# A change to a kernel

A Trainium2 kernel in raw Bass. Each change is traced through the code before it is run; then its result is given, and at the end why.

## The inputs

From the reference program:

~~~python
D_MODEL = 1024
BATCH = 1
SEQ = 256
DEPTH = 1
CHUNK = 64
Q_BLOCK = 128
DSA_HEADS = 8
DSA_HEAD_DIM = D_MODEL // DSA_HEADS
IDX_HEADS = 8
IDX_DIM = 64
IDX_TOPK_MAX = 256
GLA_HEADS = 4
GLA_DK = D_MODEL // 2 // GLA_HEADS
GLA_DV = D_MODEL // GLA_HEADS
GATE_RANK = 16
GATE_TAU = 16.0
N_EXPERTS = 32
TOP_K = 4
D_FF = D_MODEL
SWIGLU_LIMIT = 7.0
SWIGLU_ALPHA = 1.702
EXPERT_BLOCK = 128
EPS = 1e-6
IN_SIZES = (DSA_HEADS * DSA_HEAD_DIM, DSA_HEADS * DSA_HEAD_DIM, DSA_HEADS * DSA_HEAD_DIM,
            IDX_HEADS * IDX_DIM, IDX_DIM, IDX_HEADS,
            GLA_HEADS * GLA_DK, GLA_HEADS * GLA_DK, GLA_HEADS * GLA_DV, GLA_HEADS * GLA_DV,
            GATE_RANK, D_MODEL, D_MODEL)
IN_WIDTH = sum(IN_SIZES)
kernel_name = 'hybrid_dsa_gla_moe_adaln_block'
_drawn_inputs = setup_inputs
def setup_inputs(seed: int = 0) -> dict:
    key = jax.random.key(seed)
    ks = jax.random.split(key, 24)
    D = D_MODEL
    def nrm(k, shape, scale):
        return jax.random.normal(k, shape, jnp.float32) * scale
    return {
        'x': nrm(ks[0], (BATCH, SEQ, D), 1.0),
        'c': nrm(ks[1], (BATCH, D), 1.0),
        'w_ada': nrm(ks[2], (DEPTH, D, 6 * D), D ** -0.5),
        'b_ada': nrm(ks[3], (DEPTH, 6 * D), 0.02),
        'norm1_g': 1.0 + nrm(ks[4], (DEPTH, D), 0.02),
        'w_in': nrm(ks[5], (DEPTH, D, IN_WIDTH), D ** -0.5),
        'w_gate_lr': nrm(ks[6], (DEPTH, GATE_RANK, GLA_HEADS * GLA_DK), GATE_RANK ** -0.5),
        'b_gate': nrm(ks[7], (DEPTH, GLA_HEADS * GLA_DK), 0.1),
        'gla_norm_g': 1.0 + nrm(ks[8], (DEPTH, GLA_DV), 0.02),
        'w_branch_a': nrm(ks[9], (DEPTH, DSA_HEADS * DSA_HEAD_DIM, D), (DSA_HEADS * DSA_HEAD_DIM) ** -0.5),
        'w_branch_b': nrm(ks[10], (DEPTH, GLA_HEADS * GLA_DV, D), (GLA_HEADS * GLA_DV) ** -0.5),
        'w_out': nrm(ks[11], (DEPTH, D, D), D ** -0.5),
        'norm2_g': 1.0 + nrm(ks[12], (DEPTH, D), 0.02),
        'router_w': nrm(ks[13], (DEPTH, D, N_EXPERTS), D ** -0.5),
        'router_b': nrm(ks[14], (DEPTH, N_EXPERTS), 0.01),
        'w_gate_up': nrm(ks[15], (DEPTH, N_EXPERTS, D, 2 * D_FF), D ** -0.5),
        'b_gate_up': nrm(ks[16], (DEPTH, N_EXPERTS, 2 * D_FF), 0.02),
        'w_down': nrm(ks[17], (DEPTH, N_EXPERTS, D_FF, D), D_FF ** -0.5),
        'b_down': nrm(ks[18], (DEPTH, N_EXPERTS, D), 0.02),
        'final_g': 1.0 + nrm(ks[19], (D,), 0.02),
    }
def setup_inputs(seed=0):
    import zlib
    import numpy as np
    out = dict(_drawn_inputs(seed))
    spreads = {}
    factors = {'gla_norm_g': 3.889,
     'b_gate_up': 6.732,
     'b_down': 8.0,
     'final_g': 7.897,
     'router_b': 3.764}
    for name, (base, spread) in spreads.items():
        noise = np.random.default_rng([zlib.crc32(name.encode()), seed]).standard_normal(out[name].shape)
        drawn = base * np.exp(spread * noise) if base else spread * noise
        out[name] = __import__('jax').numpy.asarray(drawn.astype(out[name].dtype))
    for name, factor in factors.items():
        out[name] = (out[name] * factor).astype(out[name].dtype)
    return out
~~~

## The kernel

This version passes the check below. Parts that the changes do not touch are left out, as marked.

~~~python
import itertools
import math
from contextlib import ExitStack
import concourse.bass as bass
from concourse import mybir
F32 = mybir.dt.float32
I32 = mybir.dt.int32
BF16 = mybir.dt.bfloat16
ALU = mybir.AluOpType
ACT = mybir.ActivationFunctionType
AX = mybir.AxisListType
ds = bass.ds
P = 128
CHUNK = 64
# ... lines 15 to 25 left out
PLAN = (
# ... lines 27 to 34 left out
    + [("lg0", "V"), ("lg1", "V"), ("gb0", "V"), ("gb1", "V"), ("pt0", "A"), ("pt1", "A"), ("lg2", "V"), ("lg3", "V")]
    + [("ya0", "A"), ("ya1", "A"), ("lg4", "V"), ("lg5", "V"), ("gb2", "V"), ("gb3", "V")]
    + [(f"pt{i}", "A") for i in range(2, 6)] + [(f"o{i}", "V") for i in range(4)] + [("ya2", "A"), ("ya3", "A")]
    + [("ga0", "A"), ("ga1", "A"), ("ga2", "A"), ("ga3", "A"), ("ab0", "V")]
# ... lines 39 to 46 stand in the diff
FIRST = ["ada0", "ada1", "ada2", "colA", "xT0", "xT2", "ada3", "colB", "xT1", "xT3"]
TAKEN = [(name, TAKER[name]) for name in FIRST] + PLAN[10:]
OUT_COUNT = {name: 1 + sum(1 for _, w in TAKEN[:n] if w == who) for n, (name, who) in enumerate(TAKEN)}
PIECES = (
# ... lines 51 to 54 left out
    + [p for r, (kind, c) in enumerate((k, c) for k in ("ga", "gm", "wa", "wb") for c in range(2))
       for p in ((kind, c, f"{kind}{2 * c + 1}"), ("ada", 4 + r, f"sum{r}"))]
    + [("wo", 0, "wo1"), ("wo", 1, "wo3")]
)
PIECE_NO = {(kind, c): n for n, (kind, c, _) in enumerate(PIECES)}
def hybrid_block(nc, x, c, w_ada, b_ada, norm1_g, w_in, w_gate_lr, b_gate, gla_norm_g, w_branch_a, w_branch_b, w_out,
                 norm2_g, router_w, router_b, w_gate_up, b_gate_up, w_down, b_down, final_g, out):
    _, T, D = x.shape
    TT, KT = T // P, D // P
    H = D // P
    IH = 8
    GH = 4
    DV = D // GH
    NCH = T // CHUNK
    RANK = w_gate_lr.shape[1]
    E = w_gate_up.shape[1]
    MAXB = E + T * TOP_K // SLOTS
    NP2 = 4
    assert TT == 2 and KT == 8 and D // GH // 2 == P and w_gate_lr.shape[2] == GH * P and E == 32
    sizes = dict(qa=D, ka=D, va=D, qi=IH * IDX_DIM, ki=IDX_DIM, wi=IH, qb=GH * P, kb=GH * P, vb=D, gb=D, lr=RANK, ga=D, gm=D)
# ... lines 75 to 80 left out
    def piece_source(kind, i):
        w = {"ada": w_ada, "wa": w_branch_a, "wb": w_branch_b, "wo": w_out}.get(kind, w_in)
        return columns(w, col.get(kind, 0) + 512 * i, 512)
    with ExitStack() as ctx:
        KB = 1024
        base = 16512
        def sb(name, at_kb, shape, dt=F32):
            return nc.alloc_sbuf_tensor_at(name, shape, dt, offset=base + int(at_kb * KB))
        def sem(name):
            return ctx.enter_context(nc.semaphore(name))
        piece = [sb(f"piece{i}", 16 * i, [P, KT, 512]) for i in range(NP2)]
        gu_slot = [sb(f"gu_slot{j}", 8 * j, [P, 2048]) for j in range(8)]
        dn_slot = [sb(f"dn_slot{j}", 64 + 8 * j, [P, 2, D]) for j in range(4)]
        bd = sb("bd", 96, [E, D])
        bias3 = sb("bias3", 100, [3 * E, 2 * D], BF16)
        vb = sb("vb", 64, [P, TT, D])
# ... lines 97 to 101 left out
        S = [None, sb("S1", 72, [P, GH * DV]), sb("S2", 84, [P, GH * DV]), sb("S3", 92, [P, GH * DV])]
# ... lines 103 to 109 left out
        xs = sb("xs", 104, [P, TT, D])
        hT = sb("hT", 112, [P, KT, T])
        h2 = sb("h2", 112, [P, TT, D])
# ... lines 113 to 115 left out
        junk = sb("junk", 120, [P, D])
# ... lines 117 to 119 left out
        mergedT = sb("mergedT", 136, [P, KT, T])
# ... lines 121 to 127 left out
        h2T = sb("h2T", 160, [P, KT, T])
# ... lines 129 to 133 left out
        gt1 = sb("gt1", 168, [P, D])
        sc2g = sb("sc2g", 172, [P, D])
        sh2 = sb("sh2", 176, [P, D])
        gt2 = sb("gt2", 180, [P, D])
# ... lines 138 to 143 left out
        fgb = sb("fgb", 190, [P, D])
        ident = sb("ident", 194, [P, P])
        ones = sb("ones", 194.5, [P, P])
        inv32 = sb("inv32", 195, [P, P])
        stack = sb("stack", 197.0, [P, 32])
        before = sb("before", 195.5, [P, P])
        silc = sb("silc", 196, [P, KT, 32])
        gng = sb("gng", 200.75, [P, DV])
        wr = sb("wr", 201.75, [P, KT, E])
        rb = sb("rb", 202.75, [1, E])
# ... lines 154 to 176 left out
        sq = small("sq", [P, 8])
        sqe = small("sqe", [P, 8])
        root = small("root", [P, 8])
        rs = small("rs", [P, 8])
        rt_a = small("rt_a", [P, 8])
        rt_b = small("rt_b", [P, 8])
# ... lines 183 to 186 left out
        chosen = sb("chosen", 185.5, [P, TT, E])
        eexp = sb("eexp", 185.75, [P, TT, E])
        wts = sb("wts", 186, [P, TT, E])
        slot_id = sb("slot_id", 186.25, [P, TT, E])
# ... lines 191 to 193 left out
        cumx = sb("cumx", 187.25, [P, E])
        le = sb("le", 187.5, [MAXB + 1, E])
        eofc = sb("eofc", 187.75, [MAXB + 1, 1])
        eofw = sb("eofw", 177, [MAXB + 1, 3 * E])
# ... lines 198 to 204 stand in the diff
        table_w = small("table_w", [1, MAXB + 1], I32)
        table_used = small("table_used", [1, E], I32)
        table_n = small("table_n", [1, 1], I32)
        number = small("number", [P, 1])
        expert_no = small("expert_no", [3 * E, 1])
        of_block = small("of_block", [3 * E, MAXB + 1])
        primer = small("primer", [P, 14])
# ... lines 212 to 221 left out
        act_t = sb("act_t", 138, [P, 512])
        actT = sb("actT", 140, [P, 4, P])
        ysb = sb("ysb", 142, [P, 512])
        sel = sb("sel", 144, [P, TT, SLOTS])
        selw = sb("selw", 144.5, [P, TT, 2, SLOTS])
        selwT = sb("selwT", 145.5, [P, T])
        wT = sb("wT", 147, [E, T])
        esel = sb("esel", 148, [3 * E, SLOTS], BF16)
        final = sb("final", 0, [P, TT, D])
        junk2 = sb("junk2", 132, [P, D])
        bank = [ctx.enter_context(nc.psum_tensor(f"bank{i}", [P, 512], F32)) for i in range(8)]
        sum_bank = [[bank[6], bank[7]], [bank[4], bank[5]]]
        tile_full = sem("tile_full")
        out_act = sem("out_act")
# ... lines 236 to 251 left out
        merged_ready, x2_ready, x2ss_ready, x2var_ready, x2root_ready, h2_ready = (
            sem(n) for n in ("merged_ready", "x2_ready", "x2ss_ready", "x2var_ready", "x2root_ready", "h2_ready"))
        eofc_ready = sem("eofc_ready")
        rneg_ready, rexp_ready, chosen_ready, wts_ready, tables_ready = (
            sem(n) for n in ("rneg_ready", "rexp_ready", "chosen_ready", "wts_ready", "tables_ready"))
        gu_in = [sem(f"gu_in{j}") for j in range(8)]
        dn_in = [sem(f"dn_in{j}") for j in range(4)]
        bgu_in, bd_in = sem("bgu_in"), sem("bd_in")
        gu_used = [sem(f"gu_used{j}") for j in range(8)]
        dn_used = [sem(f"dn_used{j}") for j in range(3)]
# ... lines 262 to 265 left out
        selw_ready, selwT_full, selw_out = sem("selw_ready"), sem("selwT_full"), sem("selw_out")
        gu_full, gcl_ready, ucl_ready, sig_ready, gs_ready, act_ready = (
            sem(n) for n in ("gu_full", "gcl_ready", "ucl_ready", "sig_ready", "gs_ready", "act_ready"))
        actT_full, actT_out, y_full, y_out, sc_full, acc_out = (
            sem(n) for n in ("actT_full", "actT_out", "y_full", "y_out", "sc_full", "acc_out"))
# ... lines 271 to 274 left out
        def tile(name):
            return bank[NUMBER[name] % 8]
# ... lines 277 to 283 left out
        def wait_out(eng, name):
            eng.wait_ge(out_act if TAKER[name] == "A" else out_dve, OUT_COUNT[name])
        class Steps:
# ... lines 287 to 293 left out
            def settle(self):
                self.eng.wait_ge(*self.last)
        block = ctx.enter_context(nc.Block())
        @block.sync
        def _(sp):
            def load_expert_piece(e, j):
                if j < 8:
                    sp.dma_start(gu_slot[j][:], w_gate_up[0, e, j * P:(j + 1) * P, :] if isinstance(e, int) else
                                 w_gate_up[0, ds(e, 1), j * P:(j + 1) * P, :].rearrange("a p n -> p (a n)")).then_inc(gu_in[j], 16)
# ... lines 303 to 310 stand in the diff
                sp.dma_start(piece[n % NP2][:], piece_source(kind, i)).then_inc(piece_in[n % NP2], 16)
                if n == 3:
                    sp.dma_start(wsm[:, :, 0:96], columns(w_in, col["ki"], 96)).then_inc(wsm_in, 16)
                    sp.dma_start(wsm[:, :, 96:P], columns(w_in, col["lr"], 32)).then_inc(wsm_in, 16)
                if n == 4:
                    sp.dma_start(wgl[:], w_gate_lr[0]).then_inc(wgl_in, 16)
                if n == 7:
                    sp.dma_start(gng[:], gla_norm_g[0:1, :].to_broadcast([P, DV])).then_inc(late_in, 16)
                    sp.dma_start(wr[:], router_w[0].rearrange("(k p) n -> p k n", p=P)).then_inc(late_in, 16)
                    sp.dma_start(rb[:], router_b[0:1, :]).then_inc(late_in, 16)
                if kind in ("wa", "wb"):
                    wait_tile(sp, "o3")
                    load_expert_piece(0, 8 + 2 * (kind == "wb") + i)
            for j in range(8):
                user = [last for n, (_, _, last) in enumerate(PIECES) if n % NP2 == j // 2][-1]
                wait_read(sp, user)
                load_expert_piece(0, j)
            sp.wait_ge(tables_ready, 1)
            with sp.Fori(1, E) as e:
                free = sp.value_load(table_used[0:1, ds(e, 1)], min_val=1, max_val=MAXB + 1)
                for j in range(12):
                    here, used = (gu_in[j], gu_used[j]) if j < 8 else (dn_in[j - 8], (dn_used + [y_full])[j - 8])
                    sp.wait_ge(here, 16 * e)
                    sp.wait_ge(used, free)
                    load_expert_piece(e, j)
            for t in range(TT):
                sp.wait_ge(fin_ready, t + 1)
                sp.dma_start(out[0, t * P:(t + 1) * P, :], final[:, t, :]).then_inc(stored, 16)
            sp.wait_ge(stored, 16 * TT)
        @block.gpsimd
        def _(pool):
            step = Steps(pool, pool_step)
            step(nc.gpsimd.memset(ident[:], 0.0))
            step(nc.gpsimd.memset(ones[:], 1.0))
            step(nc.gpsimd.memset(inv32[:], 1.0 / 32))
            step(nc.gpsimd.memset(stack[:], 0.0))
            step(nc.gpsimd.iota(iota[:], [[1, SLOTS]], base=0, channel_multiplier=0, allow_small_or_imprecise_dtypes=True))
            step.settle()
            step(nc.gpsimd.affine_select(out=ident[:], in_=ident[:], compare_op=ALU.not_equal, fill=1.0, base=0,
                                         pattern=[[-1, P]], channel_multiplier=1))
            for q in range(4):
                v = stack[32 * q:32 * q + 32, :]
                step.settle()
                step(nc.gpsimd.affine_select(out=v, in_=v, compare_op=ALU.not_equal, fill=1.0, base=0,
                                             pattern=[[-1, 32]], channel_multiplier=1))
            step.settle()
            step(nc.gpsimd.affine_select(out=before[:], in_=ones[:], compare_op=ALU.is_gt, fill=0.0, base=0,
                                         pattern=[[1, P]], channel_multiplier=-1))
            step(nc.gpsimd.memset(reset[:], 1.0))
            step.settle()
# ... lines 361 to 367 left out
            pool.dma_start(sc2g[:], norm2_g[0:1, :].to_broadcast([P, D])).then_inc(g2_in, 16)
            for part, dst in ((2, gt1), (3, sh2), (5, gt2), (4, fgb)):
                pool.dma_start(dst[:], b_ada[0:1, part * D:(part + 1) * D].to_broadcast([P, D])).then_inc(brow_in, 16)
# ... lines 371 to 375 left out
            pool.dma_start(fgb[:], final_g.rearrange("(a n) -> a n", a=1).to_broadcast([P, D])).then_inc(fg_in, 16)
            step(nc.gpsimd.iota(steps8[:], [[SLOTS, T // SLOTS]], base=0, channel_multiplier=0,
                                allow_small_or_imprecise_dtypes=True))
            step.settle()
# ... lines 380 to 387 left out
        def _(act):
# ... lines 389 to 391 left out
            act.dma_start(param_rows[KT:3 * KT, :], b_ada[0, 0:2 * D].rearrange("(k p) -> k p", p=P)).then_inc(param_in, 16)
            act.dma_start(param_rows[3 * KT:4 * KT, :], norm1_g[0].rearrange("(k p) -> k p", p=P)).then_inc(param_in, 16)
            act.dma_start(param_rows[4 * KT:4 * KT + GH, :], b_gate[0].rearrange("(h p) -> h p", p=P)).then_inc(param_in, 16)
            act.dma_start(xs[:], x[0].rearrange("(t p) n -> p t n", p=P)).then_inc(x_in, 16)
            def take(name, *ops):
                wait_tile(act, name)
                for n, (o, i, f, kw) in enumerate(ops):
                    ins = A(o, i, f, **kw)
                    if n == len(ops) - 1:
                        step(ins, out_act)
                    else:
                        step(ins)
# ... lines 404 to 436 left out
            def take_rows(dst, kind, i):
                cc, t = divmod(i, TT)
# ... lines 439 to 456 left out
            for t in range(TT):
                take(f"kdT{t}", (kdt[:, t, :], tile(f"kdT{t}")[:], ACT.Copy, {}))
            take("AT", (AT[:], tile("AT")[:], ACT.Copy, {}))
# ... lines 460 to 465 left out
            def exps(g):
                n, w = (4, P) if g < 2 else (2, 2 * P)
                act.wait_ge(nmx_ready, g + 1)
                for j in range(n):
                    ins = A(prob[g % 4][:, j * w:(j + 1) * w], prob[g % 4][:, j * w:(j + 1) * w], ACT.Exp,
                            bias=nmx[:, 4 * g + j:4 * g + j + 1], accum_out=esum[:, 4 * g + j:4 * g + j + 1])
                    step(ins, exp_ready if j == n - 1 else None)
            def gate_sig(i):
                cc, t = divmod(i, TT)
                wait_tile(act, f"gb{i}")
                step(A(yb[:, t, 512 * cc:512 * cc + 512], tile(f"gb{i}")[:], ACT.Sigmoid), gsig_ready)
            def take_probT(g):
                if g >= 4:
                    wait_tile(act, f"ya{g - 4}")
                take(f"pt{g}", (probT[g % 4][:], tile(f"pt{g}")[:], ACT.Copy, {}))
            def take_ya(i):
                t, half = divmod(i, 2)
                take(f"ya{i}", (yaT[:, 4 * half:4 * half + 4, t * P:(t + 1) * P],
                                tile(f"ya{i}")[:].rearrange("p (h q) -> p h q", h=4), ACT.Copy, {}))
# ... lines 485 to 500 left out
            for i in range(4):
                wait_tile(act, f"o{i}")
                for j in range(2):
                    step(A(ojunk[:], tile(f"o{i}")[:, j * DV:(j + 1) * DV], ACT.Square,
                           accum_out=sq[:, 2 * i + j:2 * i + j + 1]), oss_ready)
                    step.settle()
            act.wait_ge(ovar_ready, 1)
            step(A(root[:], sqe[:], ACT.Sqrt), oroot_ready)
            take_ya(2)
            take_ya(3)
            def take_sig(dst, kind, i):
                take(f"{kind}{i}", (dst[:, 2 * i:2 * i + 2, :].rearrange("p a b -> p (a b)"), tile(f"{kind}{i}")[:], ACT.Sigmoid, {}))
            def take_T(dst, kind, i):
                t, half = divmod(i, 2)
                take(f"{kind}{i}", (dst[:, 4 * half:4 * half + 4, t * P:(t + 1) * P],
                                    tile(f"{kind}{i}")[:].rearrange("p (h q) -> p h q", h=4), ACT.Copy, {}))
# ... lines 517 to 520 left out
            for i in range(4):
                take_T(ybT, "yT", i)
            take_sig(gmT, "gm", 0)
            take_sig(gmT, "gm", 1)
# ... lines 525 to 542 stand in the diff
            act.wait_ge(gath_full, 1)
            step(A(gx[:], bank[6][:], ACT.Copy), gx_out)
            act.wait_ge(gxT_full, 1)
            step(A(xg[:].rearrange("p j s -> p (j s)"), bank[7][:], ACT.Copy), xg_out)
            take("wt", (wT[:], tile("wt")[0:E, 0:T], ACT.Copy, {}))
            act.wait_ge(tables_ready, 1)
            nb = act.value_load(table_n[0:1, 0:1], min_val=1, max_val=MAXB)
            with act.Fori(0, nb) as g:
# ... lines 551 to 553 left out
                A(sig[:], bank[0][:], ACT.Sigmoid, scale=ALPHA).then_inc(sig_ready, 1)
                act.wait_ge(gath_full, g2_)
                A(gx[:], bank[2][:], ACT.Copy).then_inc(gx_out, 1)
                act.wait_ge(actT_full, g1_)
                A(actT[:].rearrange("p c s -> p (c s)"), bank[4][:], ACT.Copy).then_inc(actT_out, 1)
                act.wait_ge(gxT_full, g2_)
                A(xg[:].rearrange("p j s -> p (j s)"), bank[3][:], ACT.Copy).then_inc(xg_out, 1)
                act.wait_ge(selwT_full, g1_)
                A(selwT[:], bank[1][:, 0:T], ACT.Copy).then_inc(selw_out, 1)
                act.wait_ge(y_full, g2_)
                A(ysb[:], bank[5][:], ACT.Copy).then_inc(y_out, 1)
            step(A(warm[:, 0:1], ident[:, 0:1], ACT.Sqrt))
            for t in range(TT):
                act.wait_ge(add_done, t + 1)
                step(A(junk2[:], xs[:, t, :], ACT.Square, accum_out=sq[:, t:t + 1]), fss_ready)
                step.settle()
            act.wait_ge(fvar_ready, 1)
            step(A(root[:, 0:TT], sqe[:, 0:TT], ACT.Sqrt), froot_ready)
        @block.vector
        def _(dve):
            V = nc.vector
            step = Steps(dve, dve_step)
            def chain(ins, signal=None):
                step(ins, signal)
                step.settle()
            def inverse_root(n, count, seen, var_ready, root_ready, first=0):
                c_ = slice(first, first + n)
                dve.wait_ge(*seen)
                chain(V.tensor_scalar(sqe[:, c_], sq[:, c_], 1.0 / count, EPS, ALU.mult, ALU.add), var_ready)
                dve.wait_ge(root_ready, 1 if n > 1 else first + 1)
                chain(V.reciprocal(rt_a[:, c_], root[:, c_]))
                chain(V.tensor_tensor(rt_b[:, c_], rt_a[:, c_], rt_a[:, c_], ALU.mult))
                chain(V.tensor_tensor(rt_b[:, c_], rt_b[:, c_], sqe[:, c_], ALU.mult))
                chain(V.tensor_scalar(rt_b[:, c_], rt_b[:, c_], -0.5, 1.5, ALU.mult, ALU.add))
                chain(V.tensor_tensor(rs[:, c_], rt_a[:, c_], rt_b[:, c_], ALU.mult))
            dve.wait_ge(csig_ready, 1)
            chain(V.tensor_tensor(csig[:], csig[:], ccol, ALU.mult))
            step(V.tensor_copy(silc[:], csig[:].unsqueeze(2).to_broadcast([P, KT, 32])), silc_ready)
            inverse_root(TT, D, (xss_ready, TT), xvar_ready, xroot_ready)
            for t in range(TT):
                step(V.tensor_scalar(xn[:, t, :], xs[:, t, :], rs[:, t:t + 1], None, ALU.mult), xn_ready)
# ... lines 595 to 599 left out
            def take_xT(i):
                t, half = divmod(i, 2)
# ... lines 602 to 637 left out
            for t in range(TT):
                first = 2 * t * CHUNK + CHUNK
# ... lines 640 to 679 left out
            def logits(g):
# ... lines 681 to 688 left out
                chain(V.scalar_tensor_tensor(L, tile(f"lg{g}")[:].rearrange("p (h s) -> p h s", h=n), float(P) ** -0.5,
                                             keep[t][:].unsqueeze(1).to_broadcast([P, n, w]), ALU.mult, ALU.add), out_dve)
                chain(V.tensor_reduce(mx[:, 4 * g:4 * g + n], L, AX.X, ALU.max))
                chain(V.tensor_scalar(nmx[:, 4 * g:4 * g + n], mx[:, 4 * g:4 * g + n], -1.0, None, ALU.mult), nmx_ready)
            def normalize(g):
                n, w = (4, P) if g < 2 else (2, T)
                dve.wait_ge(exp_ready, g + 1)
                chain(V.reciprocal(erec[:, 4 * g:4 * g + n], esum[:, 4 * g:4 * g + n]))
# ... lines 697 to 699 left out
            def gate(i):
                cc, t = divmod(i, TT)
                dst = yb[:, t, 512 * cc:512 * cc + 512]
# ... lines 703 to 705 left out
                step(V.tensor_tensor(dst, dst, gng[:].unsqueeze(1).to_broadcast([P, 2, DV]), ALU.mult))
# ... lines 707 to 723 left out
            inverse_root(8, DV, (oss_ready, 8), ovar_ready, oroot_ready)
            for i in range(4):
                t, half = divmod(i, 2)
# ... lines 727 to 734 left out
            def take_sum(r):
                cols_ = slice(512 * (r % 2), 512 * (r % 2) + 512)
                dst = (gt1, sh2, sc2g, gt2)[r // 2][:, cols_]
                wait_tile(dve, f"ab{r}")
                if r // 2 == 2:
                    chain(V.tensor_tensor(dst, tile(f"ab{r}")[:], dst, ALU.mult))
                    step(V.tensor_tensor(dst, dst, fgb[:, cols_], ALU.add), out_dve)
                else:
                    step(V.tensor_tensor(dst, tile(f"ab{r}")[:], dst, ALU.add), out_dve)
            def take_wa(i):
                wait_tile(dve, f"wa{i}")
                wait_out(dve, f"ga{i}")
                step(V.tensor_tensor(mergedT[:, 2 * i:2 * i + 2, :].rearrange("p a b -> p (a b)"), tile(f"wa{i}")[:],
                                     gaT[:, 2 * i:2 * i + 2, :].rearrange("p a b -> p (a b)"), ALU.mult), out_dve)
            def take_wb(i):
                m = mergedT[:, 2 * i:2 * i + 2, :].rearrange("p a b -> p (a b)")
# ... lines 751 to 754 left out
            def take_wo(i):
                cc, t = divmod(i, TT)
                xv = xs[:, t, 512 * cc:512 * cc + 512]
                wait_tile(dve, f"wo{i}")
                chain(V.tensor_tensor(tmp[:], tile(f"wo{i}")[:], gt1[:, 512 * cc:512 * cc + 512], ALU.mult), out_dve)
                chain(V.tensor_tensor(xv, xv, tmp[:], ALU.add), x2_ready)
# ... lines 761 to 769 stand in the diff
                                                ALU.mult, ALU.add), h2_ready)
            def weigh(r):
                n = PIECE_NO["ada", 4 + r]
                w, dst = piece[n % NP2], modq[r % 2]
# ... lines 774 to 782 left out
            take_sum(0)
            weigh(2)
            take_sum(1)
            dve.wait_ge(bgu_in, 48)
            chain(V.tensor_scalar(bgu[:, D:2 * D], bgu[:, D:2 * D], 1.0, None, ALU.add))
# ... lines 788 to 791 left out
            take_sum(2)
# ... lines 793 to 798 left out
            take_sum(3)
# ... lines 800 to 802 left out
            take_sum(4)
            take_wb(0)
            take_wb(1)
            weigh(6)
            take_sum(5)
            take_wb(2)
            take_wb(3)
# ... lines 810 to 821 stand in the diff
                chain(V.tensor_copy(lg[:, t, 0:E], tile(f"rl{t}")[:, 0:E]), out_dve)
                chain(V.max(r8[:, t, :], lg[:, t, 0:E]))
                step(V.tensor_scalar(nr8[:, t:t + 1], r8[:, t, 0:1], -1.0, None, ALU.mult), rneg_ready)
# ... lines 825 to 837 stand in the diff
                                            ALU.add, ALU.mult))
            step.settle()
            for t in range(TT):
                ins = V.tensor_scalar(sel[:, t, :], iota[:], 1.0, first_slot[:, t:t + 1], ALU.add, ALU.is_equal)
            ins.then_inc(sel_ready, 1)
            counts = tile("rt")[:, TT * E:TT * E + E]
            dve.wait_ge(numbers_ready, 1)
            chain(V.tensor_tensor(over[:], counts.unsqueeze(2).to_broadcast([P, E, T // SLOTS]),
                                  steps8[:].unsqueeze(1).to_broadcast([P, E, T // SLOTS]), ALU.is_gt))
            chain(V.tensor_reduce(blocks[:], over[:], AX.X, ALU.add))
            chain(V.tensor_tensor_scan(cum[:], ones[:, 0:E], blocks[:], 0.0, ALU.mult, ALU.add))
            chain(V.tensor_scalar(le[:], cum[0:MAXB + 1, :], number[0:MAXB + 1, :], None, ALU.is_le))
            chain(V.tensor_reduce(eofc[:], le[:], AX.X, ALU.add))
            step(V.tensor_copy(eofw[:], eofc[:].to_broadcast([MAXB + 1, 3 * E])), eofc_ready)
            chain(V.tensor_tensor(cumx[:], cum[:], blocks[:], ALU.subtract))
            for t in range(TT):
                chain(V.scalar_tensor_tensor(slot_id[:, t, :], cumx[:], float(SLOTS), tile("rt")[:, t * E:(t + 1) * E],
# ... lines 855 to 860 stand in the diff
            step(V.tensor_copy(table_e[:], eof[:]))
            step(V.tensor_scalar(need_w[:], eof[:], 16.0, 16.0, ALU.mult, ALU.add))
            chain(V.tensor_scalar(usedf[:], cumx[0:1, :], 1.0, None, ALU.add))
            step(V.tensor_copy(table_w[:], need_w[:]))
            step(V.tensor_copy(table_used[:], usedf[:]))
            chain(V.tensor_copy(table_n[:], cum[0:1, E - 1:E]), tables_ready)
            def select(e):
                for t in range(TT):
# ... lines 869 to 886 stand in the diff
                    cols_ = slice(512 * q, 512 * q + 512)
                    dve.wait_ge(row_added if q else acc_out, g1_)
                    for t in range(TT):
                        ins = V.tensor_tensor(rowt[:, t, :], sum_bank[t][q][:], gt2[:, cols_], ALU.mult)
                    ins.then_inc(row_scaled[q], 1)
                    dve.wait_ge(row_scaled[q], g1_)
                    for t in range(TT):
                        ins = V.tensor_tensor(xs[:, t, cols_], xs[:, t, cols_], rowt[:, t, :], ALU.add)
                    ins.then_inc(acc_out if q else row_added, 1)
            nb = dve.value_load(table_n[0:1, 0:1], min_val=1, max_val=MAXB)
            with dve.Fori(0, nb) as g:
                g1_ = dve.snap(g + 1)
                e = dve.value_load(table_e[0:1, ds(g + 1, 1)], min_val=0, max_val=E - 1)
# ... lines 900 to 906 left out
                V.tensor_scalar(ucl[:], bank[1][:], LIMIT + 1.0, 1.0 - LIMIT, ALU.min, ALU.max).then_inc(ucl_ready, 1)
                dve.wait_ge(sig_ready, g1_)
                V.scalar_tensor_tensor(gcl[:], bank[0][:], LIMIT, sig[:], ALU.min, ALU.mult).then_inc(gs_ready, 1)
                dve.wait_ge(gs_ready, g1_)
                V.scalar_tensor_tensor(act_t[:], gcl[:], GATE_MOST, ucl[:], ALU.min, ALU.mult).then_inc(act_ready, 1)
                dve.wait_ge(selwT_full, g1_)
                select_weights(e, ds(g + 1, 1))
            dve.wait_ge(acc_out, dve.snap(nb + 1))
            for t in range(TT):
# ... lines 916 to 919 left out
                chain(V.tensor_tensor(xs[:, t, :], xs[:, t, :], rowt[:].rearrange("p q n -> p (q n)"), ALU.add), add_done)
            inverse_root(TT, D, (fss_ready, TT), fvar_ready, froot_ready)
            dve.wait_ge(fg_in, 16)
            dve.wait_ge(gu_in[0], 16 * E)
            for t in range(TT):
                step(V.scalar_tensor_tensor(final[:, t, :], xs[:, t, :], rs[:, t:t + 1], fgb[:], ALU.mult, ALU.mult), fin_ready)
        @block.tensor
        def _(pe):
            M = nc.tensor.matmul
            filled = [0]
            def begin(name):
                assert PLAN[filled[0]][0] == name, (PLAN[filled[0]][0], name)
                if filled[0] >= 8:
                    wait_out(pe, PLAN[filled[0] - 8][0])
                filled[0] += 1
                return tile(name)
            def full(ins):
                ins.then_inc(tile_full, 1)
            def arrived(kind, c):
                n = PIECE_NO[kind, c]
                pe.wait_ge(piece_in[n % NP2], 16 * (n // NP2 + 1))
                return piece[n % NP2]
            def modulation_part(name, a):
                w = arrived("ada", a)
                ps = begin(name)
                for r in range(2):
                    for q in range(4):
                        k = 4 * r + q
                        ins = M(ps[32 * q:32 * q + 32, :], silc[:, k, :], w[:, k, :], start=(r == 0), stop=(r == 1),
                                tile_position=(0, 32 * q))
                full(ins)
            def by_feature(kind, c, src):
                w = arrived(kind, c)
                for j in range(2):
                    ps = begin(f"{kind}{2 * c + j}")
                    for f in range(2):
                        for k in range(KT):
                            a = (2 * j + f) * P
                            ins = M(ps[:, f * T:(f + 1) * T], w[:, k, a:a + P], src[:, k, :], start=(k == 0), stop=(k == KT - 1))
                    full(ins)
            def by_token(kind, c, src):
                w = arrived(kind, c)
                for t in range(TT):
                    ps = begin(f"{kind}{2 * c + t}")
                    for k in range(KT):
                        ins = M(ps[:], src[:, k, t * P:(t + 1) * P], w[:, k, :], start=(k == 0), stop=(k == KT - 1))
                    full(ins)
# ... lines 967 to 974 left out
            nc.tensor.transpose(bank[7][:, 0:4 * KT + GH], param_rows[:], ident[0:4 * KT + GH, 0:4 * KT + GH]).then_inc(param_full, 1)
# ... lines 976 to 1089 left out
            def prob_transposes(g):
# ... lines 1091 to 1094 left out
                full(ins)
            def attend(i):
                ps = begin(f"ya{i}")
                t, half = divmod(i, 2)
                if t == 0:
                    wait_out(pe, f"pt{i}")
                    for j in range(4):
                        h = 4 * half + j
                        ins = M(ps[:, j * P:(j + 1) * P], va[:, 0, h * P:(h + 1) * P], probT[i][:, j * P:(j + 1) * P],
                                start=True, stop=True)
                else:
                    wait_out(pe, f"pt{3 + 2 * half}")
                    for j in range(4):
                        h = 4 * half + j
                        g = 2 + h // 2
                        for s_ in range(TT):
                            a = ((h % 2) * 2 + s_) * P
                            ins = M(ps[:, j * P:(j + 1) * P], va[:, s_, h * P:(h + 1) * P], probT[g % 4][:, a:a + P],
                                    start=(s_ == 0), stop=(s_ == TT - 1))
                full(ins)
# ... lines 1115 to 1117 left out
            by_token("gb", 0, hT)
# ... lines 1119 to 1126 left out
            by_token("gb", 1, hT)
# ... lines 1128 to 1131 left out
            for i in range(4):
                t, half = divmod(i, 2)
                ps = begin(f"o{i}")
                for j in range(2):
                    h = 2 * half + j
                    vcols = slice(h * DV, (h + 1) * DV)
                    for n in (2 * t, 2 * t + 1):
                        r = 64 * (n % 2)
                        a = (h * 2 + n // 2) * CHUNK
                        ins = M(ps[r:r + 64, j * DV:(j + 1) * DV], AT[r:r + 64, a:a + CHUNK], vb[r:r + 64, t, vcols],
                                start=True, stop=(n == 0))
                    for n in (2 * t, 2 * t + 1):
                        r = 64 * (n % 2)
                        if n > 0:
                            ins = M(ps[r:r + 64, j * DV:(j + 1) * DV], qe[:, h, n * CHUNK:(n + 1) * CHUNK], S[n][:, vcols],
                                    start=False, stop=True)
                full(ins)
            attend(2)
            attend(3)
            def add_parts(r):
                ps = begin(f"ab{r}")
                pe.wait_ge(modq_ready, r + 1)
                full(M(ps[:], ones[:], modq[r % 2][:], start=True, stop=True))
            by_feature("ga", 0, hT)
            by_feature("ga", 1, hT)
            add_parts(0)
            for i in range(4):
                t, half = divmod(i, 2)
                wait_out(pe, f"o{2 * t + 1}")
                transposes(f"yT{i}", yb, t, half)
            r = 2
            for kind, src in (("gm", hT), ("wa", yaT), ("wb", ybT)):
                for cc in range(2):
                    by_feature(kind, cc, src)
# ... lines 1166 to 1192 stand in the diff
                    for q in range(2):
                        ins = M(into[64 * q:64 * q + 64, :], sel[:, t, :], h2[:, t, 512 * q:512 * q + 512],
                                start=(t == 0), stop=(t == TT - 1))
                        if also is not None and t == 0 and q == 0:
                            ins.then_inc(also, 1)
                ins.then_inc(gath_full, 1)
            def gather_transposes(into):
                for j in range(4):
                    ins = nc.tensor.transpose(into[:, j * P:(j + 1) * P], gx[:, j * P:(j + 1) * P], ident[:])
                ins.then_inc(gxT_full, 1)
            pe.wait_ge(sel_ready, 1)
            gather(bank[6])
            ps = begin("te")
            pe.wait_ge(eofc_ready, 1)
            full(M(ps[0:3 * E, 0:MAXB + 1], eofw[:], ident[0:MAXB + 1, 0:MAXB + 1], start=True, stop=True))
            pe.wait_ge(gx_out, 1)
            gather_transposes(bank[7])
            ps = begin("wt")
            pe.wait_ge(wts_ready, TT)
            for t in range(TT):
                ins = nc.tensor.transpose(ps[0:E, t * P:(t + 1) * P], wts[:, t, :], ident[:])
            full(ins)
            def scatter():
                for t in range(TT):
                    for q in range(2):
                        ins = M(sum_bank[t][q][:], selwT[64 * q:64 * q + 64, t * P:(t + 1) * P], ysb[64 * q:64 * q + 64, :],
                                start=True, stop=True)
                ins.then_inc(sc_full, 1)
            pe.wait_ge(bias3_ready, 1)
# ... lines 1222 to 1227 stand in the diff
                landed = pe.value_load(table_w[0:1, ds(g, 1)], min_val=16, max_val=16 * E)
                pe.wait_ge(xg_out, g1_)
                pe.wait_ge(selw_ready, g1_)
                pe.wait_ge(selw_out, g1_)
                for k in range(KT):
                    pe.wait_ge(gu_in[k], landed)
                    for u in range(2):
                        for q in range(2):
                            cols_ = slice(1024 * u + 512 * q, 1024 * u + 512 * q + 512)
                            ins = M(bank[u][64 * q:64 * q + 64, :], xg[:, k % 4, 64 * (k // 4):64 * (k // 4) + 64],
                                    gu_slot[k][:, cols_], start=(k == 0), stop=(k == KT - 1))
                    ins.then_inc(gu_used[k] if k < KT - 1 else gu_full, 1)
                    if k == 0:
                        for u in range(2):
                            for q in range(2):
                                cols_ = slice(1024 * u + 512 * q, 1024 * u + 512 * q + 512)
                                M(bank[u][64 * q:64 * q + 64, :], esel[:], bias3[:, cols_], start=False, stop=False)
                        pe.wait_ge(y_out, g1_)
                        scatter()
                pe.wait_ge(sel_ready, g2_)
                gather(bank[2], gu_used[KT - 1])
                pe.wait_ge(ucl_ready, g1_)
                for t in range(TT):
                    ins = nc.tensor.transpose(bank[1][:, t * P:(t + 1) * P], selw[:, t, :, :].rearrange("p a s -> p (a s)"), ident[:])
                ins.then_inc(selwT_full, 1)
# ... lines 1253 to 1259 stand in the diff
                pe.wait_ge(actT_out, g1_)
                for f in range(KT):
                    if f % 2 == 0:
                        pe.wait_ge(dn_in[f // 2], landed)
                    for q in range(2):
                        ins = M(bank[5][64 * q:64 * q + 64, :], actT[:, f % 4, 64 * (f // 4):64 * (f // 4) + 64],
                                dn_slot[f // 2][:, f % 2, 512 * q:512 * q + 512], start=(f == 0), stop=(f == KT - 1))
                    if f % 2 == 1:
                        ins.then_inc(dn_used[f // 2] if f < KT - 1 else y_full, 1)
            pe.wait_ge(bd_in, 16)
            wait_out(pe, "wt")
            pe.wait_ge(acc_out, pe.snap(nb + 1))
            def bias_rows(t):
                for q in range(2):
                    M(sum_bank[t][q][:], wT[:, t * P:(t + 1) * P], bd[:, 512 * q:512 * q + 512], start=True, stop=False)
            def last_rows(t):
                for q in range(2):
                    ins = M(sum_bank[t][q][:], selwT[64 * q:64 * q + 64, t * P:(t + 1) * P], ysb[64 * q:64 * q + 64, :],
# ... lines 1278 to 1280 left out
            pe.wait_ge(selw_out, pe.snap(nb + 1))
            pe.wait_ge(y_out, pe.snap(nb + 1))
# ... lines 1283 to 1285 left out
_INS = ['x', 'c', 'w_ada', 'b_ada', 'norm1_g', 'w_in', 'w_gate_lr', 'b_gate', 'gla_norm_g', 'w_branch_a', 'w_branch_b',
        'w_out', 'norm2_g', 'router_w', 'router_b', 'w_gate_up', 'b_gate_up', 'w_down', 'b_down', 'final_g']
# ... lines 1288 to 1301 left out
~~~

## The check

Each version is built for the chip and then run in the instruction-level simulator with its race detector on. The run must end, and the outputs must be finite and agree with the reference within bounds. A version can fail by a data race, a semaphore race, a deadlock, NaN or inf, wrong values, a read of memory that it has not written, or a refusal by the build. The simulator fills memory that was never written with NaN and refuses most reads of bytes that still belong to an earlier tile. The race detector takes semaphore waits and drains, with what follows from them, as order. Queue order serves between TensorE's matmuls and transposes, except in the row-tile case below; on another engine it does not order a compute instruction's write after an earlier compute instruction's read, whatever the distance. It also counts as data races, when nothing orders them, two engines on one PSUM bank and 32-partition quadrant, reads included; two matmuls from different row tiles of one tiling mode into one bank and quadrant; and two Pool instructions in which different Q7 cores both read or both write the same 16 partitions, the cores being counted from each operand's start partition. A wait on an engine's compute instruction covers its earlier compute instructions. Most reads of SBUF or PSUM bytes last written under another tensor's name are refused, padding included.

## Change 1, to the kernel above

~~~diff
--- before.py
+++ after.py
@@ -39,8 +39,8 @@
     + [(f"yT{i}", "A") for i in range(4)] + [("gm0", "A"), ("gm1", "A"), ("ab1", "V")]
     + [("gm2", "A"), ("gm3", "A"), ("ab2", "V"), ("wa0", "V"), ("wa1", "V"), ("ab3", "V")]
     + [("wa2", "V"), ("wa3", "V"), ("ab4", "V"), ("wb0", "V"), ("wb1", "V"), ("ab5", "V")]
-    + [("wb2", "V"), ("wb3", "V"), ("ab6", "V"), ("wo0", "V"), ("wo1", "V"), ("ab7", "V"), ("wo2", "V"), ("wo3", "V")]
-    + [("hh0", "A"), ("hh1", "A"), ("rl0", "V"), ("hh2", "A"), ("hh3", "A"), ("rl1", "V"), ("rt", "V"), ("te", "V"), ("wt", "A")]
+    + [("wb2", "V"), ("wb3", "V"), ("ab6", "V"), ("wo0", "V"), ("wo2", "V"), ("ab7", "V"), ("wo1", "V"), ("wo3", "V")]
+    + [("hh0", "A"), ("hh1", "A"), ("rp0", "A"), ("rl0", "V"), ("hh2", "A"), ("hh3", "A"), ("rp1", "A"), ("rl1", "V"), ("rt", "V"), ("te", "V"), ("wt", "A")]
 )
 NUMBER = {name: n for n, (name, _) in enumerate(PLAN)}
 TAKER = dict(PLAN)
@@ -198,7 +198,7 @@
         first_slot = small("first_slot", [P, TT])
         steps8 = small("steps8", [P, T // SLOTS])
         over = sb("over", 188.25, [P, E, T // SLOTS])
-        rpart = sb("rpart", 176, [P, T])
+        rpart = sb("rpart", 152, [P, T])
         eof = small("eof", [1, MAXB + 1])
         need_w = small("need_w", [1, MAXB + 1])
         table_e = small("table_e", [1, MAXB + 1], I32)
@@ -303,8 +303,9 @@
                 else:
                     i = j - 8
                     rows = slice(2 * i * P, 2 * (i + 1) * P)
-                    sp.dma_start(dn_slot[i][:], w_down[0, e, rows, :].rearrange("(i p) n -> p i n", p=P) if isinstance(e, int) else
-                                 w_down[0, ds(e, 1), rows, :].rearrange("a (i p) n -> p (a i) n", p=P)).then_inc(dn_in[i], 16)
+                    sp.dma_start(dn_slot[i][:].rearrange("p r n -> p (r n)"),
+                                 w_down[0, e, rows, :].rearrange("(p r) n -> p (r n)", r=2) if isinstance(e, int) else
+                                 w_down[0, ds(e, 1), rows, :].rearrange("a (p r) n -> p (a r n)", r=2)).then_inc(dn_in[i], 16)
             for n, (kind, i, last) in enumerate(PIECES):
                 if n >= NP2:
                     wait_read(sp, PIECES[n - NP2][2])
@@ -525,18 +526,19 @@
             take_sig(gmT, "gm", 2)
             take_sig(gmT, "gm", 3)
             step(A(warm[:, 0:1], ident[:, 0:1], ACT.Sqrt))
-            for i in range(4):
-                cc, t = divmod(i, TT)
-                act.wait_ge(x2_ready, i + 1)
-                step.settle()
-                step(A(junk[:, 0:512], xs[:, t, 512 * cc:512 * cc + 512], ACT.Square, accum_out=sq[:, 2 * cc + t:2 * cc + t + 1]),
-                     x2ss_ready)
-                if cc == 1:
-                    act.wait_ge(x2var_ready, t + 1)
-                    step(A(root[:, t:t + 1], sqe[:, t:t + 1], ACT.Sqrt), x2root_ready)
+            for t in range(TT):
+                for cc in range(2):
+                    act.wait_ge(x2_ready, 2 * t + cc + 1)
+                    step.settle()
+                    step(A(junk[:, 0:512], xs[:, t, 512 * cc:512 * cc + 512], ACT.Square, accum_out=sq[:, 2 * cc + t:2 * cc + t + 1]),
+                         x2ss_ready)
+                act.wait_ge(x2var_ready, t + 1)
+                step(A(root[:, t:t + 1], sqe[:, t:t + 1], ACT.Sqrt), x2root_ready)
+            for t in range(TT):
+                take_T(h2T, "hh", 2 * t)
+                take_T(h2T, "hh", 2 * t + 1)
+                take(f"rp{t}", (rpart[:, t * P:(t + 1) * P], tile(f"rp{t}")[:, 0:P], ACT.Copy, {}))
             step(A(warm[:, 1:2], ident[:, 0:1], ACT.Exp))
-            for i in range(4):
-                take_T(h2T, "hh", i)
             for t in range(TT):
                 act.wait_ge(rneg_ready, t + 1)
                 step(A(eexp[:, t, :], lg[:, t, 0:E], ACT.Exp, bias=nr8[:, t:t + 1]), rexp_ready)
@@ -761,9 +763,9 @@
                 cols_ = slice(512 * cc, 512 * cc + 512)
                 step(V.tensor_tensor(h2[:, t, cols_], xv, sc2g[:, cols_], ALU.mult))
             def second_norm(t):
-                dve.wait_ge(x2ss_ready, 3 + t)
+                dve.wait_ge(x2ss_ready, 2 * t + 2)
                 chain(V.tensor_tensor(sq[:, t:t + 1], sq[:, t:t + 1], sq[:, TT + t:TT + t + 1], ALU.add))
-                inverse_root(1, D, (x2ss_ready, 3 + t), x2var_ready, x2root_ready, first=t)
+                inverse_root(1, D, (x2ss_ready, 2 * t + 2), x2var_ready, x2root_ready, first=t)
                 for half in range(2):
                     cols_ = slice(512 * half, 512 * half + 512)
                     step(V.scalar_tensor_tensor(h2[:, t, cols_], h2[:, t, cols_], rs[:, t:t + 1], sh2[:, cols_],
@@ -810,12 +812,17 @@
             weigh(7)
             take_sum(6)
             take_wo(0)
+            take_wo(2)
+            take_sum(7)
+            second_norm(0)
             take_wo(1)
-            take_sum(7)
-            take_wo(2)
-            second_norm(0)
             take_wo(3)
             second_norm(1)
+            for n, s_ in enumerate(gu_used + dn_used + [y_full]):
+                step(V.memset(primer[:, n:n + 1], 0.0), s_)
+            step(V.memset(primer[:, 13:14], 0.0), acc_out)
+            step(V.memset(selwT[:], 0.0), selw_out)
+            step(V.memset(ysb[:], 0.0), y_out)
             step(V.memset(lg[:, :, E:E + TOP_K], PAD))
             for t in range(TT):
                 wait_tile(dve, f"rl{t}")
@@ -825,13 +832,6 @@
                 chain(V.memset(r8[:, t, TOP_K:8], PAD))
                 chain(V.match_replace(lgw[:, t, :], r8[:, t, :], lg[:, t, :], GONE))
                 step(V.tensor_scalar(chosen[:, t, :], lgw[:, t, 0:E], GONE, None, ALU.is_equal), chosen_ready)
-            for t in range(TT):
-                dve.wait_ge(rexp_ready, t + 1)
-                step.settle()
-                chain(V.scalar_tensor_tensor(wts[:, t, :], eexp[:, t, :], 1.0, chosen[:, t, :], ALU.mult, ALU.mult,
-                                             accum_out=rt_a[:, t:t + 1]))
-                chain(V.reciprocal(rt_b[:, t:t + 1], rt_a[:, t:t + 1]))
-                chain(V.tensor_scalar(wts[:, t, :], wts[:, t, :], rt_b[:, t:t + 1], None, ALU.mult), wts_ready)
             wait_tile(dve, "rt")
             for t in range(TT):
                 step(V.scalar_tensor_tensor(first_slot[:, t:t + 1], tile("rt")[:, t * E:t * E + 1], 1.0, chosen[:, t, 0:1],
@@ -855,6 +855,13 @@
                                              ALU.mult, ALU.add), out_dve if t == 1 else None)
                 chain(V.scalar_tensor_tensor(slot_id[:, t, :], slot_id[:, t, :], 1.0, chosen[:, t, :], ALU.add, ALU.mult))
                 chain(V.tensor_scalar(slot_id[:, t, :], slot_id[:, t, :], -1.0, None, ALU.add))
+            for t in range(TT):
+                dve.wait_ge(rexp_ready, t + 1)
+                step.settle()
+                chain(V.scalar_tensor_tensor(wts[:, t, :], eexp[:, t, :], 1.0, chosen[:, t, :], ALU.mult, ALU.mult,
+                                             accum_out=rt_a[:, t:t + 1]))
+                chain(V.reciprocal(rt_b[:, t:t + 1], rt_a[:, t:t + 1]))
+                chain(V.tensor_scalar(wts[:, t, :], wts[:, t, :], rt_b[:, t:t + 1], None, ALU.mult), wts_ready)
             wait_tile(dve, "te")
             step(V.tensor_scalar(of_block[:], tile("te")[0:3 * E, 0:MAXB + 1], expert_no[:], None, ALU.is_equal))
             chain(V.tensor_scalar(eof[:], tile("te")[0:1, 0:MAXB + 1], float(E - 1), None, ALU.min), out_dve)
@@ -869,18 +876,13 @@
                     ins = V.tensor_scalar(sel[:, t, :], iota[:], slot_id[:, t, ds(e, 1)], None, ALU.is_equal)
                 ins.then_inc(sel_ready, 1)
             def select_weights(e, g):
+                one = slice(0, 1) if isinstance(e, int) else ds(e, 1)
                 V.tensor_scalar(esel[:], ones[0:3 * E, 0:SLOTS], of_block[:, g], None, ALU.mult)
                 for t in range(TT):
                     ins = V.tensor_scalar(selw[:, t, :, :], iota[:].unsqueeze(1).to_broadcast([P, 2, SLOTS]),
-                                          slot_id[:, t, ds(e, 1)], wts[:, t, ds(e, 1)], ALU.is_equal, ALU.mult)
+                                          slot_id[:, t, one], wts[:, t, one], ALU.is_equal, ALU.mult)
                 ins.then_inc(selw_ready, 1)
-            e0 = dve.value_load(table_e[0:1, 0:1], min_val=0, max_val=E - 1)
-            select_weights(e0, slice(0, 1))
-            for n, s_ in enumerate(gu_used + dn_used + [y_full]):
-                step(V.memset(primer[:, n:n + 1], 0.0), s_)
-            step(V.memset(primer[:, 13:14], 0.0), acc_out)
-            step(V.memset(selwT[:], 0.0), selw_out)
-            step(V.memset(ysb[:], 0.0), y_out)
+            select_weights(0, slice(0, 1))
             def add_rows(g1_):
                 dve.wait_ge(sc_full, g1_)
                 for q in range(2):
@@ -1166,27 +1168,37 @@
                     add_parts(r - 1)
                     r += 1
             pe.wait_ge(merged_ready, 4)
-            by_token("wo", 0, mergedT)
-            add_parts(7)
-            by_token("wo", 1, mergedT)
+            for t in range(TT):
+                for c in range(2):
+                    w = arrived("wo", c)
+                    ps = begin(f"wo{2 * c + t}")
+                    for k in range(KT):
+                        ins = M(ps[:], mergedT[:, k, t * P:(t + 1) * P], w[:, k, :], start=(k == 0), stop=(k == KT - 1))
+                    full(ins)
+                if t == 0:
+                    add_parts(7)
             pe.wait_ge(late_in, 48)
             for t in range(TT):
                 for half in range(2):
                     pe.wait_ge(h2_ready, 2 * t + half + 1)
                     transposes(f"hh{2 * t + half}", h2, t, half)
+                ps = begin(f"rp{t}")
+                for r in range(2):
+                    wait_out(pe, f"hh{2 * t + r}")
+                    for q in range(4):
+                        k = 4 * r + q
+                        ins = M(ps[32 * q:32 * q + 32, 0:P], wr[:, k, :], h2T[:, k, t * P:(t + 1) * P], start=(r == 0), stop=(r == 1))
+                full(ins)
                 ps = begin(f"rl{t}")
-                for k in range(KT):
-                    if k % 4 == 0:
-                        wait_out(pe, f"hh{2 * t + k // 4}")
-                    M(ps[:, 0:E], h2T[:, k, t * P:(t + 1) * P], wr[:, k, :], start=(k == 0), stop=False)
-                full(M(ps[:, 0:E], ones[0:1, :], rb[:], start=False, stop=True))
+                M(ps[:, 0:E], ones[0:1, :], rb[:], start=True, stop=False)
+                wait_out(pe, f"rp{t}")
+                full(M(ps[:, 0:E], rpart[:, t * P:(t + 1) * P], stack[:], start=False, stop=True))
             ps = begin("rt")
             pe.wait_ge(chosen_ready, 1)
             M(ps[:, 0:E], before[:], chosen[:, 0, :], start=True, stop=True)
+            M(ps[:, E:3 * E], ones[:], chosen[:, 0:1, :].to_broadcast([P, 2, E]), start=True, stop=False)
             pe.wait_ge(chosen_ready, 2)
-            M(ps[:, E:2 * E], ones[:], chosen[:, 0, :], start=True, stop=False)
-            M(ps[:, E:2 * E], before[:], chosen[:, 1, :], start=False, stop=True)
-            M(ps[:, 2 * E:3 * E], ones[:], chosen[:, 0, :], start=True, stop=False)
+            M(ps[:, E:2 * E], before[:], chosen[:, 1, :], start=False, stop=False)
             full(M(ps[:, 2 * E:3 * E], ones[:], chosen[:, 1, :], start=False, stop=True))
             def gather(into, also=None):
                 for t in range(TT):
@@ -1222,6 +1234,7 @@
             pe.wait_ge(tables_ready, 1)
             nb = pe.value_load(table_n[0:1, 0:1], min_val=1, max_val=MAXB)
             wait_out(pe, "te")
+            wait_out(pe, "wt")
             with pe.Fori(0, nb) as g:
                 g1_ = pe.snap(g + 1)
                 g2_ = pe.snap(g + 2)
@@ -1253,7 +1266,7 @@
                 pe.wait_ge(acc_out, g2_)
                 pe.wait_ge(act_ready, g1_)
                 for j in range(4):
-                    ins = nc.tensor.transpose(bank[4][:, j * P:(j + 1) * P], act_t[:, j * P:(j + 1) * P], ident[:])
+                    ins = nc.tensor.transpose(bank[4][:, j * P:(j + 1) * P], act_t[:].rearrange("p (i m r) -> p i r m", i=2, r=2)[:, j // 2, j % 2, :], ident[:])
                 ins.then_inc(actT_full, 1)
                 pe.wait_ge(gx_out, g2_)
                 gather_transposes(bank[3])
~~~

### Trace

1. The diff, in order.
- PLAN: the order becomes wo0, wo2, ab7, wo1, wo3; rp0 and rp1 (taker "A") are added, so later tiles shift by one or two banks.
- `rpart` moves from 176 to 152 KB.
- The `dn_slot` loads take rows as `(p r)`.
- ACT: squares go token tile by token tile; rp takes are added; the Exp warm-up moves.
- DVE `second_norm`: thresholds become `2 * t + 2`. The take order changes, and the primers and memsets of selwT and ysb move up.
- DVE: `wts` moves after slot_id. `select_weights(0, ...)` replaces a table load.
- PE: wo is reordered, the router is split into rp and rl, rt is rewritten, `wait_out(pe, "wt")` is added, and the act transposes become strided.

2. Do the three orders of tiles agree? PE fills t=0: wo0, wo2, ab7; then t=1: wo1, wo3. DVE takes wo0, wo2, sum 7, wo1, wo3. PLAN says the same, so `begin`'s assertion and OUT_COUNT hold. For the rest PE fills hh0 hh1 rp0 rl0 hh2 hh3 rp1 rl1 rt te wt. ACT takes hh0 hh1 rp0 hh2 hh3 rp1 wt, and DVE takes rl0 rl1 rt te. These agree. The last uses of the wo pieces are still wo1 and wo3, as PIECES names them.

3. Does the second norm deadlock or miscount? `x2_ready` reaches 1 (wo0), 2 (wo2), 3 (wo1), 4 (wo3); ACT waits for 1, 2, then `x2var_ready` 1, then 3, 4. DVE runs `second_norm(0)` before `take_wo(1)`, waits for x2ss 2, and raises x2var 1, which ACT needs before 3. For t=1 the thresholds are 4 and 2. Columns sq[t] and sq[2+t] hold both halves of tile t. `junk` is rewritten after `step.settle()`. h2's first write precedes the settled chains of `second_norm`. No cycle.

4. Do the earlier memsets hit live bytes? ysb (142 to 144 KB) lies over mergedT (136 to 144), last read by PE in wo3; DVE has waited for tile wo3 in `take_wo(3)`, which covers earlier PE matmuls. selwT at 145.5 lies over tensors whose declarations are left out. The primer increments now come before tables_ready, which PE and ACT await before their loops, so they stay ordered before the loop increments: PE still sees y_out 1 and selw_out 1 on trip 0.

5. rpart at 152 KB occupies 1 KB. ACT writes 128 columns per t after tile rp_t, and PE reads them after `wait_out(pe, f"rp{t}")`, so the read has a writer under its own name. The old place, 176, is inside sh2, which `second_norm(1)` still reads; 152 avoids that. Tensors declared in lines 121 to 127 are unseen; tile rp0 follows h2_ready and all of PE's branch matmuls.

6. Do the down-projection rows still meet their activations? dn_slot[i][p, r] holds row 256i + 2p + r. For f = 4h + j the matmul uses slot f//2 = 2h + j//2 and r = j%2: row 512h + 256(j//2) + 2p + j%2. The transpose takes column 256(j//2) + 2m + j%2 of act_t, and half h sits at partitions 64h. f=0: row 2p with column 2m. f=5: h=1, j=1, row 512 + 2p + 1 with column 2m + 1. f=7: row 768 + 2p + 1 with column 256 + 2m + 1 of half 1. All match. The dynamic source groups a size-1 `a` in front, as the gate/up load also does.

7. rt: the first matmul fills 0:E. The second, `start=True`, fills E:3E with the sum over chosen[:, 0], twice through a broadcast. By the Trainium skill's PSUM page it clears the bits of the whole bank, not data, and sets those of E:3E. The next two matmuls, without start, then add: E:2E gets before·chosen1, 2E:3E gets ones·chosen1. The values equal the old ones. `stop=False` on the last write to E:2E has no effect on the chip according to the same page. The moving operand is [P, 2, E] against an output of 2E columns: the element counts agree at 64.

8. wts and selection. PE waits `wts_ready` TT only after filling te, and DVE computes wts before waiting for te; rexp comes from ACT before gath_full. No cycle. Is block 0 always expert 0? The first gather already uses column 0 of chosen, and SP preloads expert 0, so the constant matches what the block holds. `of_block[:, 0]` is settled by the chains before.

9. Banks at loop entry: the base count of PLAN is in left-out lines. `scatter()` on trip 0 writes banks 4 to 7, and the loop's early writes reach 0 and 1; the added `wait_out(pe, "wt")` covers ACT's read of wt wherever it falls, and "te" is awaited too. ACT takes wt after xg_out, which needs only gxT_full, so the new wait ends.

10. Router split, arithmetic. rp: quadrant q accumulates k = q and k = 4 + q over two matmuls; start clears only that quadrant's bits. rl adds the bias and then rpart.T @ stack, where stack[32q + e, e] = 1: the sum over q. Its stationary [128, 128] and moving [128, 32] shapes fit.

11. Router split, legality. The added line is `M(ps[32 * q:32 * q + 32, 0:P], wr[:, k, :], h2T[:, k, t * P:(t + 1) * P], start=(r == 0), stop=(r == 1))`. For q=3 the output starts at partition 96. The Trainium skill's TensorE page allows a column tile at 0, 32, 64 or 96, provided the instruction's tile position matches. The printed matmul with the same layout, in `modulation_part`, carries `tile_position=(0, 32 * q)`. The new one carries none. Printed matmuls without the argument start at partition 0 or 64 only (`64 * q`, `r = 64 * (n % 2)`), so some position is derived there. None shows 96 being derived. Does the default serve at 96? No printed line closes this: the code names the position precisely in the layout that reaches 96. A refusal would come while the kernel is built, before anything runs.

12. Weighing. Order, semaphores, data layout and PSUM flags close in steps 2 to 10. Open are the unstated position of the q=3 column tile, and more faintly the three-dimensional moving operand of rt. The first is the heavier, is the same on every schedule, and would be met first. The forecast is a build refusal at rp0 with q=3, with considerable doubt, since the layout itself is legal on the chip.

Verdict before the run: the build refuses it (chance of passing: 42 in 100).

### Result

The version passed the check.

## Why change 1 passed

A near version failed with a data race:

~~~text
PsumBankConflict: PSUM bank conflict (core 0): PE WRITE(bank5) and the earlier Activation READ(bank5) both use PSUM bank 5, partitions 0-31, and nothing orders them: the earlier instruction is Activation instruction #131 and engine PE is only synchronized with Activation instructions through #130.
Prior Instruction I-729 : ACT Activation wait:S[tile_full]>=118 out=[dt.float32@wT_206_set:[[256, 32], [1, 256]]] in=[dt.float32@bank5_set:[[512, 32], [1, 256]], 0, 1, 0] func=ActivationFunctionType.Copy  update:S[out_act]++1
[cut]
~~~

From that version to this one:

~~~diff
--- before.py
+++ after.py
@@ -1235,4 +1235,5 @@
             nb = pe.value_load(table_n[0:1, 0:1], min_val=1, max_val=MAXB)
             wait_out(pe, "te")
+            wait_out(pe, "wt")
             with pe.Fori(0, nb) as g:
                 g1_ = pe.snap(g + 1)
~~~

The easiest place to break is PE's loop entry. `scatter()` on trip 0 writes banks 4 to 7 through `sum_bank`, while ACT may still be copying tile wt into `wT`.

The message shows wt is taken at `tile_full` 118 and sits in bank 5. Entry 117 of PLAN modulo 8 is 5, so the two added rp tiles moved wt there from bank 3.

The trip-0 waits do not cover that copy. `xg_out` 1 is raised by the ACT step just before it, which is likely the #130 of the message, the wt copy being #131. `selw_out` 1 and `y_out` 1 come from DVE memsets, and `wait_out(pe, "te")` follows a DVE take.

The near version lacks only `wait_out(pe, "wt")`. The PE write it reports is likely the last matmul of `scatter()`.

Before the change, bank 3's first loop write shown was `gather_transposes(bank[3])`, behind `gx_out` 2, which ACT raises after the wt copy.

The deciding rule, in the check's statement, the message and the Trainium skill's PSUM page, is that two engines on one bank and quadrant must be ordered. The skill says such an overlap on trn2 raises `PSUM_COLLISION`; the near version on a chip is not run.

The trace in hindsight. Step 11 went wrong. From "The new one carries none" it moved to a likely build refusal, assuming that the column tile at partition 96 would not be derived without `tile_position`. No printed line or rule supports a refusal. The TensorE page takes the column tile from where the output starts in PSUM and allows 96. Printed matmuls such as `bank[u][64 * q:64 * q + 64, :]` already leave a nonzero position to be derived. An omitted argument whose value follows from the operands should have stayed a minor doubt. The passing version contains this line, so it is no fault.

Step 12's fainter doubt, the three-dimensional moving operand of rt, reopens what step 7 had closed by matching its 64 elements; it passes too.

Step 9 reached the right line and closed it "wherever it falls", which is sound, but did not say why the other waits fail to cover bank 5: `y_out` 1 and `selw_out` 1 are DVE's, and `xg_out` 1 precedes the wt copy.

To carry over. When tiles are added to a rotating PSUM bank plan, check the last tiles' new banks against the first fixed-bank writes that follow, and which engine raises each primed semaphore that seems to order them.
